# A change to a kernel

A Trainium2 kernel in raw Bass. Each change is traced through the code before it is run; then its result is given, and at the end why.

## The inputs

From the reference program:

~~~python
D_MODEL = 2048
BATCH = 1
SEQ = 256
DEPTH = 1
MIX_DIM = D_MODEL
RWKV_HEAD = 64
RWKV_DIM = MIX_DIM // 2
RWKV_HEADS = RWKV_DIM // RWKV_HEAD
RWKV_DECAY_LORA = max(32, int(round(1.8 * RWKV_DIM ** 0.5 / 32)) * 32)
RWKV_AAA_LORA = max(32, int(round(1.8 * RWKV_DIM ** 0.5 / 32)) * 32)
RWKV_MV_LORA = max(32, int(round(0.6 * RWKV_DIM ** 0.5 / 32)) * 32)
RWKV_GATE_LORA = max(32, int(round(0.6 * RWKV_DIM ** 0.8 / 32)) * 32)
RWKV_GN_EPS = RWKV_HEAD * 1e-5
RWKV_L2_EPS = 1e-12
GDN_HEAD = 128
GDN_V_DIM = MIX_DIM - RWKV_DIM
GDN_V_HEADS = GDN_V_DIM // GDN_HEAD
GDN_QK_HEADS = GDN_V_HEADS // 2
GDN_QK_DIM = GDN_QK_HEADS * GDN_HEAD
GDN_CONV = 4
GDN_CHUNK = 64
GDN_L2_EPS = 1e-6
GDN_NORM_EPS = 1e-6
D_FF = -(-8 * D_MODEL // (3 * 256)) * 256
NORM_EPS = 1e-5
N_RWKV_IN = 3 * RWKV_DIM + RWKV_DECAY_LORA + RWKV_AAA_LORA + RWKV_GATE_LORA
N_GDN_IN = 2 * GDN_QK_DIM + 2 * GDN_V_DIM + 2 * GDN_V_HEADS
N_IN = N_RWKV_IN + N_GDN_IN
N_MIXERS = 4
EPS = 1e-6
def setup_inputs(seed=0):
    out = dict(first_inputs(seed))
    for name, value in second_inputs(seed + 1).items():
        if name != "x":
            out[name + "_2"] = value
    return out
def setup_inputs(seed=0):
    import zlib
    import numpy as np
    out = dict(_drawn_inputs(seed))
    spreads = {}
    factors = {'rwkv_w_up': 25.684,
     'rwkv_a0': 2.918,
     'rwkv_k_k': 12.072,
     'rwkv_r_k': 2.847,
     'rwkv_ln_b': 5.388,
     'ffn_conv_b_2': 8.0}
    for name, (base, spread) in spreads.items():
        noise = np.random.default_rng([zlib.crc32(name.encode()), seed]).standard_normal(out[name].shape)
        drawn = base * np.exp(spread * noise) if base else spread * noise
        out[name] = __import__('jax').numpy.asarray(drawn.astype(out[name].dtype))
    for name, factor in factors.items():
        out[name] = (out[name] * factor).astype(out[name].dtype)
    return out
~~~

## The kernel

This version passes the check below. Parts that the changes do not touch are left out, as marked.

~~~python
from contextlib import ExitStack
import concourse.bass as bass
from concourse import mybir
F32 = mybir.dt.float32
F32R = mybir.dt.float32r
ALU = mybir.AluOpType
ACT = mybir.ActivationFunctionType
AX_X = mybir.AxisListType.X
P = 128
T = 256
D = 2048
KT = D // P
# ... lines 13 to 15 left out
NT = T // P
UNIT = 2048
RAW_SLOTS, HI_SLOTS = 4, 2
GROUP = 8
UG = KT // 2
# ... lines 21 to 23 left out
A_HEADS = 16
# ... lines 25 to 46 left out
COL, _c = {}, 0
for _pack in PACKS:
    for _name, _rows in _pack:
        COL[_name] = _c
        _c += _rows
VEC_COLS = _c
def build(nc, io, out):
    with ExitStack() as ctx:
        sems, counts = {}, {}
        def S(name):
            if name not in sems:
                sems[name] = ctx.enter_context(nc.semaphore(name))
            return sems[name]
        def tick(ins, name, by=1):
            ins.then_inc(S(name), by)
            counts[name] = counts.get(name, 0) + by
            return counts[name]
        def waiter(engine):
            seen = {}
            def got(name, by=1):
                seen[name] = seen.get(name, 0) + by
                engine.wait_ge(S(name), seen[name])
# ... lines 69 to 71 left out
        def at(name, shape, offset, dt=F32):
            return nc.alloc_sbuf_tensor_at(name, shape, dt, offset=offset)
# ... lines 74 to 81 left out
        ident = at("ident", [P, P], o); o += 512
        ones = at("ones", [P, P], o); o += 512
        headones = at("headones", [P, P], o); o += 512
        vec = at("vec", [P, VEC_COLS], o); o += (VEC_COLS * 4 + 63) // 64 * 64
        small = at("small", [P, 256], o); o += 1024
# ... lines 87 to 89 left out
        H = at("H", [P, 2, KT, T], h0, F32R); o += 32768
        r2 = o
# ... lines 92 to 98 left out
        assert r2 + 102192 <= masks and r2 + 90112 + 16600 <= end, (r2, masks, end)
        XIN = at("XIN", [P, NT, D], r2)
        VPACK = at("VPACK", [P, len(PACKS), P], r2 + 16384)
        NSQ = at("NSQ", [P, KT, T], r2)
        NSQ_H = at("NSQ_H", [P, KT, T], h0)
        PR = at("PR", [P, NTILES, TP], r2)
        a3 = r2 + 53056
# ... lines 106 to 122 left out
        R1 = at("R1", [P, PAIRS, P], r2 + T_R * TP * 4 + 16)
        UU = at("UU", [P, PAIRS, P], r2 + T_R * TP * 4 + 16 + 4096)
        LBR = at("LBR", [P, 16, 2, P], h0)
        LKR = at("LKR", [P, 16, 2, P], h0 + 16384)
        TT = at("TT", [P, 16, P], w0)
        TM = at("TM", [P, 16, P], w0 + 8192)
        PM = at("PM", [P, 16, P], w0 + 16384)
        LO = at("LO", [P, 16, P], w0 + 24576)
# ... lines 131 to 137 stand in the diff
        CV = at("CV", [P, 4, T], w0 + 45056)
        QC, KC, VC = QKVC[:, 0:4, :], QKVC[:, 4:8, :], QKVC[:, 8:16, :]
        QG = at("QG", [P, 8, T], a3 + 16384)
        KBE = at("KBE", [P, 16, P], a3 + 24576)
        KG = at("KG", [P, 16, P], a3 + 32768)
        U0 = at("U0", [P, 16, P], a3 + 40960)
        OG = at("OG", [P, 8, T], a3)
        WT = at("WT", [P, 16, P], a3 + 8192)
        GAM = at("GAM", [P, 16, P], r2)
        AT = at("AT", [P, 16, P], r2 + 8192)
        VB = at("VB", [P, 16, P], r2 + 16384)
# ... lines 149 to 157 left out
        COLS = at("COLS", [P, NT, P], h0 + 24576)
        GSQ = at("GSQ", [P, 8, T], a3 + 24576)
        HID = at("HID", [P, 2, FT, T], r2, F32R)
        f0 = r2 + 2 * FT * T * 4
        SG = at("SG", [P, 4, T], f0)
        HS = at("HS", [P, 4, T], f0 + 4096)
        UC = at("UC", [P, 8, T + 2], f0)
        YG = at("YG", [P, 4, T], f0 + 8256)
        YV = at("YV", [P, 4, T], f0 + 12352)
        assert f0 + 16448 <= end
# ... lines 168 to 178 stand in the diff
        ps = [ctx.enter_context(nc.psum_tensor(f"ps{i}", [P, 512], F32)) for i in range(8)]
        w_in, w_out = io["w_in"][0], io["w_out"][0]
        fox = io["fox_w_in_2"][0]
        wup2 = io["ffn_w_up_2"][0]
        U_MISC1, U_IN = 0, 4
        U_OUT = U_IN + 6 * UG
        U_FFN1 = U_OUT + 2 * UG
        U_DOWN1 = U_FFN1 + 11 * UG
        U_MISC2 = U_DOWN1 + FT
        U_FOX = U_MISC2 + 4
        U_OUT2 = U_FOX + 6 * UG
# ... lines 190 to 197 left out
        N_FOX = N_MISC2 + 8
        N_OUT2 = N_FOX + 48
        N_FFN2 = N_OUT2 + 16
# ... lines 201 to 206 left out
        bank_freed = S("bank_freed")
        tile_summed = S("tile_summed")
        FREE_UNITS, FREE_BANKS = RAW_SLOTS, 8
        def rows(w, k, c0, n):
            return w[k * P:(k + 1) * P, c0:c0 + n]
        def unit_cols(u):
            return 1536 if u < U_IN else 512 if U_MISC2 <= u < U_FOX else UNIT
# ... lines 214 to 216 left out
        def _(sp):
# ... lines 218 to 244 left out
            for n in range(NT):
                sp.dma_start(XIN[:, n, :], io["x"][0, n * P:(n + 1) * P, :]).then_inc(S(f"x_landed_{n}"), 16)
            sp.wait_ge(S("vpack_zeroed"), 1)
# ... lines 248 to 280 left out
            for part, c0 in ((0, 0), (1, N_RWKV)):
                stream(U_IN + part * 3 * UG, 3, lambda g, j, c0=c0: [
                    w_in[(2 * j + i) * P:(2 * j + i + 1) * P, bass.ds(g * 1024 + c0, 1024)] for i in range(2)])
# ... lines 284 to 296 left out
            stream_gate_up(U_FFN1, gate_up(io["ffn_w_gate"][0], io["ffn_w_up"][0], 0))
            stream_down(U_DOWN1, io["ffn_w_down"][0])
# ... lines 299 to 303 left out
            stream(U_FOX, 6, lambda g, j: [
                fox[(2 * j + i) * P:(2 * j + i + 1) * P, bass.ds(g * 1024, 1024)] for i in range(2)])
            fox_out = io["fox_w_out_2"][0]
# ... lines 307 to 309 left out
            stream_down(U_DOWN2, io["ffn_w_down_2"][0])
            for n in range(NT):
                for q in range(4):
                    sp.wait_ge(S(f"y_tokens_{n}"), q + 1)
                    sp.dma_start(out[0, n * P:(n + 1) * P, q * 512:(q + 1) * 512],
                                 OUTT[:, n, q * 512:(q + 1) * 512]).then_inc(S("y_stored"), 16)
            sp.wait_ge(S("y_stored"), 16 * 4 * NT)
        @block.gpsimd
        def _(pool):
            def sel(dst, pattern, base, mult, op=ALU.is_ge, fill=0.0):
# ... lines 320 to 325 stand in the diff
                ins = nc.gpsimd.memset(v[:, :, 288:384], 0.0)
            ins.then_inc(S("misc_zeroed"), 1)
            tick(nc.gpsimd.memset(ident[:], 0.0), "pool_step")
            tick(nc.gpsimd.memset(ones[:], 1.0), "pool_step")
            own(pool, "pool_step")
            nc.gpsimd.affine_select(out=ident[:], in_=ident[:], compare_op=ALU.not_equal, fill=1.0, base=0,
                                    pattern=[[-1, P]], channel_multiplier=1).then_inc(S("ident_made"), 1)
            for i, m in enumerate((2, 4, 8, 16, 32, 64)):
                tick(nc.gpsimd.memset(off[:, i, :], 1.0), "pool_step")
            tick(nc.gpsimd.memset(upper, 1.0), "pool_step")
            tick(nc.gpsimd.memset(upper_eq, 1.0), "pool_step")
            tick(nc.gpsimd.memset(lower1[:], 1.0), "pool_step")
            tick(nc.gpsimd.memset(chunk_go[:], 1.0), "pool_step")
            own(pool, "pool_step")
            tick(nc.gpsimd.memset(chunk_go[:].rearrange("p (c t) -> p c t", t=C)[:, :, 0:1], 0.0), "pool_step")
            for i, m in enumerate((2, 4, 8, 16, 32, 64)):
# ... lines 342 to 346 left out
            tick(nc.gpsimd.memset(small[:, 80:144], 0.0), "pool_step")
            tick(nc.gpsimd.memset(causal[:], 0.0), "pool_step")
            own(pool, "pool_step")
            tick(nc.gpsimd.memset(small[:, 95:96], 1.0), "pool_step")
            own(pool, "pool_step")
            tick(nc.gpsimd.memset(small[0:64, 126:127], 1.0), "pool_step")
            own(pool, "pool_step")
            tick(nc.gpsimd.memset(small[64:128, 127:128], 1.0), "pool_step")
            own(pool, "pool_step")
            sel(causal[:], [[-1, P]], 0, 1, fill=-1e30)
            pool.sem_inc(S("masks_made"), 1)
# ... lines 358 to 362 left out
            tick(nc.gpsimd.tensor_tensor(AR[:, :, 1, :], PR[:, T_R:T_R + PAIRS, PAD:TP], EG[:], ALU.mult), "pool_step")
            own(pool, "pool_step")
            tick(nc.gpsimd.memset(R1[:], 0.0), "pool_step")
            tick(nc.gpsimd.memset(UU[:], 0.0), "pool_step")
            own(pool, "pool_step")
            pool.sem_inc(S("r_hat_made"), 1)
# ... lines 369 to 377 left out
                    tick(nc.gpsimd.tensor_tensor(TT[:, s4, :], lt, each(off[:, 0, :]), ALU.mult), "pool_step")
                    tick(nc.gpsimd.tensor_tensor(LO[:, s4, :], lt, each(off[:, 1, :]), ALU.mult), "pool_step")
# ... lines 380 to 385 left out
                    tick(nc.gpsimd.tensor_tensor(sq[:, 0:n, :], sq[:, 0:n, :], sq[:, n:2 * n, :], ALU.add), "pool_step")
# ... lines 387 to 390 left out
        def _(act):
            A = nc.scalar.activation
            def hi(u_const, g=None, step=0):
                lv = 32 * (u_const // 4 + 1)
                uv = u_const - HI_SLOTS + 1 + FREE_UNITS
                if g is not None:
                    lv = g * (8 * step) + lv
                    uv = g * step + uv
                if g is None and u_const < 4:
                    act.wait_ge(landed[u_const], 48)
                else:
                    act.wait_ge(landed[u_const % 4], lv + 16)
                act.wait_ge(unit_used, uv)
                n = unit_cols(u_const)
                A(HIW[:, u_const % 2, 0:n], RAW[:, u_const % 4, 0:n], ACT.Copy).then_inc(hi_made, 1)
# ... lines 406 to 412 left out
            def group_phase(u0, groups, evac=None, n0=0):
                def rest(g):
                    for j in range(2, UG):
                        hi(u0 + j, g, UG)
                    hi(u0 + UG, g, UG)
                    if evac:
                        evac(g)
                    hi(u0 + UG + 1, g, UG)
                with act.Fori(0, groups) as g:
                    rest(g)
            def squares(n0, half, dst=None):
                for f in range(8 * half, 8 * half + 8):
                    act.wait_ge(bank_freed, n0 + f + 1 + FREE_BANKS)
                    A((dst or NSQ)[:, f, :], X[:, f, :], ACT.Square).then_inc(S("squared"), 1)
            def root(k):
                act.wait_ge(S("variance"), k + 1)
                A(rstd[:], rstd[:], ACT.Sqrt).then_inc(S("rooted"), 1)
            def high_parts(k):
                for e in range(8):
                    act.wait_ge(S("h_full"), 8 * HN[k] + e + 1)
                    A(H[:, 0, 2 * e:2 * e + 2, :], NSQ[:, 2 * e:2 * e + 2, :], ACT.Copy).then_inc(S("h_hi"), 1)
            def out_phase(u0, n0, k):
                for g in range(2):
                    u = u0 + g * UG
                    for j in range(2, UG + 1):
                        hi(u + j)
                    squares(n0, g)
                    if g == 1:
                        root(k)
                    hi(u + UG + 1)
                high_parts(k)
            got = waiter(act)
            for dst, src in ((WA_UP[0:64, :], io["rwkv_w_up"][0]), (WA_UP[64:128, :], io["rwkv_a_up"][0]),
# ... lines 446 to 453 stand in the diff
                A(X[:, 4 * q:4 * q + 4, 0:P], ps[q][:, :].rearrange("p (f t) -> p f t", f=4), ACT.Copy)\
                    .then_inc(S("x_tiles"), 1)
            hi(0)
            hi(1)
            act.wait_ge(S("x_tiles"), 8)
            for q in range(4):
                A(NSQ[:, 4 * q:4 * q + 4, :], X[:, 4 * q:4 * q + 4, :], ACT.Square).then_inc(S("squared"), 4)
            root(0)
            high_parts(0)
            hi(2)
            hi(3)
            hi(4)
            hi(5)
            group_phase(U_IN, 3)
            for g in (3, 4, 5):
                for j in range(2, UG + 2 if g < 5 else UG):
                    hi(U_IN + g * UG + j)
# ... lines 471 to 475 left out
                    if (g, j) == (5, 4):
                        got("kq_made")
                        A(KSQ[:], KQ[:], ACT.Square).then_inc(S("hr_sq"), 1)
            def head_root():
                got("hr_var")
                A(rstd[0:16], rstd[0:16], ACT.Sqrt).then_inc(S("hr_root"), 1)
            for name, dst, bias in (("w_lora", EG, "rwkv_w0"), ("a_lora", BH, "rwkv_a0")):
                for t in range(PAIRS):
# ... lines 484 to 486 left out
                    c = COL[bias] + t
                    ins = A(dst[:, t, :], ps[b][:, (t % 2) * T:(t % 2 + 1) * T], ACT.Sigmoid, bias=vec[:, c:c + 1])
                ins.then_inc(S(f"{name}_sigmoid"), 1)
            head_root()
            got("decay_summed")
            A(EG[:], GS[:], ACT.Exp, scale=-DECAY_RATE).then_inc(S("decay_exp"), 1)
            A(ENG[:], GS[:], ACT.Exp, scale=DECAY_RATE).then_inc(S("decay_exp"), 1)
            def heads4(b):
                return ps[b][:, :].rearrange("p (h t) -> p h t", h=4)
            def inversion(PM, beside=None):
                for lev in range(1, 6):
                    for b in range(4):
                        got("inv_p")
                        A(PM[:, 4 * b:4 * b + 4, :], heads4(2 * b), ACT.Copy).then_inc(S("inv_pm"), 1)
# ... lines 501 to 516 left out
            for n in range(NT):
                for i, dst in enumerate((VTOK, BTOK, KTOK)):
                    for hb in range(2):
                        got("tok_turned")
                        A(dst[:, 4 * hb:4 * hb + 4, :], heads4(2 * i + hb), ACT.Copy).then_inc(S("tok_made"), 1)
# ... lines 522 to 535 left out
            A(RN[:], BH[:], ACT.Square).then_inc(S("hr_sq"), 1)
# ... lines 537 to 539 left out
            A(GSQ[:], QKVC[:, 0:8, :], ACT.Square).then_inc(S("hr_sq"), 1)
            A(H[:, 0, 0:PAIRS, :], BH[:], ACT.Copy).then_inc(S("mix_hi"), 1)
# ... lines 542 to 544 left out
            A(a_log, a_log, ACT.Exp).then_inc(S("a_exp"), 1)
            got("softplus_abs")
            A(RWK[32:40, 1, :], RWK[32:40, 1, :], ACT.Exp, scale=-1.0).then_inc(S("softplus_exp"), 1)
            got("softplus_plus1")
            A(RWK[32:40, 1, :], RWK[32:40, 1, :], ACT.Ln).then_inc(S("softplus_ln"), 1)
# ... lines 550 to 552 left out
            A(k_left, COLS[:, :, 96:104], ACT.Exp).then_inc(S("cols_exp"), 1)
# ... lines 554 to 558 left out
            for n in range(NT):
                n8 = slice(8 * n, 8 * n + 8)
                got("gam_diff")
                A(GAM[:, n8, :], GAM[:, n8, :], ACT.Exp).then_inc(S("gam_exp"), 1)
# ... lines 563 to 574 left out
            for b in range(4):
                got("u0_summed")
                A(U0[:, 4 * b:4 * b + 4, :], heads4(b), ACT.Copy).then_inc(S("u0_out"), 1)
            for c in range(NCH):
                for hb in range(2):
                    got("o_summed")
                    A(OG[:, 4 * hb:4 * hb + 4, c * C:(c + 1) * C],
                      ps[4 + hb][:, 0:256].rearrange("p (h t) -> p h t", h=4), ACT.Copy).then_inc(S("o_out"), 1)
            got("o_out", 2 * NCH)
            A(GSQ[:], OG[:], ACT.Square).then_inc(S("hr_sq"), 1)
            head_root()
            got("yb_full")
            A(H[:, 0, PAIRS:KT, :], OG[:], ACT.Copy).then_inc(S("mix_hi"), 1)
            def ffn_phase(u0, evac, tail):
                for j in range(2, UG):
                    hi(u0 + j)
                with act.Fori(0, 10) as g:
                    hi(u0 + UG, g, UG)
                    evac(g)
                    for j in range(1, UG):
                        hi(u0 + UG + j, g, UG)
                        tail(g, j)
                hi(u0 + 11 * UG)
                evac(10)
                hi(u0 + 11 * UG + 1)
                for j in range(1, UG):
                    tail(10, j)
            def down(u0, n0=None, last=False):
                for half in range(2):
                    b = u0 + half * (FT // 2)
                    with act.Fori(0, 5) as i:
                        for j in range(4):
                            hi(b + 2 + j, i, 4)
                    if last and half:
                        return
                    hi(b + 22)
# ... lines 611 to 614 left out
                    hi(b + 23)
# ... lines 616 to 619 left out
            def tail_ffn1(g, j):
                if j == 1:
                    act.wait_ge(bank_freed, g * 8 + (N_FFN1 + 8 + FREE_BANKS))
                    A(HID[:, 0, bass.ds(g * 4, 4), :], HS[:], ACT.Copy).then_inc(S("hid_hi"), 1)
            hi(U_OUT)
            hi(U_OUT + 1)
            out_phase(U_OUT, N_OUT, 1)
            ffn_phase(U_FFN1, evac_ffn1, tail_ffn1)
            down(U_DOWN1, N_DOWN1)
            for f in range(KT):
                act.wait_ge(S("x_scaled"), f + 1)
                A(NSQ[:, f, :], X[:, f, :], ACT.Square).then_inc(S("squared"), 1)
            root(3)
            high_parts(3)
            hi(U_MISC2 + 2)
# ... lines 635 to 662 stand in the diff
                    if i < GROUP - 1:
                        act.wait_ge(tile_summed, g * 7 + (M_FFN2 + i + 1))
                    else:
                        act.wait_ge(unit_used, g * UG + (U_FFN2 + UG + FREE_UNITS))
                    if i == 0:
                        act.wait_ge(S("hid_made"), g + 12)
                    A(UC[:, i, 2:2 + T], ps[i][:, 0:T], ACT.Copy).then_inc(bank_freed, 1)
            def tail_ffn2(g, j):
# ... lines 671 to 673 left out
                elif j == 5:
                    act.wait_ge(S("hid_full"), g + 1)
                    A(HID[:, 0, bass.ds(g * 4, 4), :], YV[:], ACT.Copy).then_inc(S("hid_hi"), 1)
            ffn_phase(U_FFN2, evac_ffn2, tail_ffn2)
            down(U_DOWN2, last=True)
            for q in range(4):
                got("turned_a")
                A(OUTT[:, 0, q * 512:(q + 1) * 512], ps[q][:, :], ACT.Copy).then_inc(S("y_tokens_0"), 1)
        @block.vector
        def _(dve):
            V = nc.vector
            def step(ins):
                tick(ins, "dve_step")
            def settle():
                own(dve, "dve_step")
            def lo(u_const, g=None, stepu=0):
                v = u_const + 1
                dve.wait_ge(hi_made, v if g is None else g * stepu + v)
                n = unit_cols(u_const)
                V.tensor_tensor(LOW[:, u_const % 4, 0:n], RAW[:, u_const % 4, 0:n],
                                HIW[:, u_const % 2, 0:n].bitcast(F32), ALU.subtract).then_inc(lo_made, 1)
# ... lines 695 to 701 left out
            def group_phase(u0, groups, evac):
                with dve.Fori(0, groups) as g:
                    for j in range(2, UG):
                        lo(u0 + j, g, UG)
                    lo(u0 + UG, g, UG)
                    evac(g)
                    lo(u0 + UG + 1, g, UG)
# ... lines 709 to 735 left out
            c0 = 0
# ... lines 737 to 755 left out
            dve.sem_inc(bank_freed, FREE_BANKS)
# ... lines 757 to 764 left out
            for f in range(3):
                summed(0, f, U_IN, nf=3)
                V.tensor_copy(PR[:, f, PAD:TP], ps[f][:, 0:T]).then_inc(bank_freed, 6 if f == 2 else 1)
            lo(5)
            def evac_in(g):
                for f in range(GROUP):
                    summed(2, f, U_IN + UG, g)
                    V.tensor_copy(PR[:, bass.ds(g * 8 + (3 + f), 1), PAD:TP], ps[f][:, 0:T])\
                        .then_inc(bank_freed, 1)
# ... lines 774 to 799 left out
            dve.wait_ge(bank_freed, N_IN + 24 + FREE_BANKS)
# ... lines 801 to 813 left out
            def head_rsqrt(scale, eps, meanwhile=None):
                got("hr_sum")
                V.tensor_scalar(rstd[0:16], ps[0][0:16, 0:T], scale, eps, ALU.mult, ALU.add).then_inc(S("hr_var"), 1)
                if meanwhile:
                    meanwhile()
                got("hr_root")
                V.reciprocal(rstd[0:16], rstd[0:16]).then_inc(S("hr_inv"), 1)
            def pair_of(b):
                return ps[b][:, :].rearrange("p (a t) -> p a t", a=2)
# ... lines 823 to 864 left out
            dve.sem_inc(S("hats_made"), 1)
# ... lines 866 to 954 left out
            dve.sem_inc(S("y_normed"), 1)
            for t in range(PAIRS):
                cw, cb = COL["rwkv_ln_w"] + t, COL["rwkv_ln_b"] + t
# ... lines 958 to 971 left out
            dve.sem_inc(S("rows_zeroed"), 1)
# ... lines 973 to 980 left out
            dve.sem_inc(S("softplus_abs"), 1)
            step(V.tensor_scalar(RWK[g32, 0, :], RWK[g32, 0, :], 0.0, None, ALU.max))
            got("softplus_exp")
            V.tensor_scalar(RWK[g32, 1, :], RWK[g32, 1, :], 1.0, None, ALU.add).then_inc(S("softplus_plus1"), 1)
# ... lines 985 to 993 left out
            V.tensor_tensor(ROWS[96:104, :].rearrange("p (c j) -> p c j", j=C),
                            gc[:, :, C - 1:C].broadcast_to([8, NCH, C]), gc, ALU.subtract).then_inc(S("rows_made"), 1)
# ... lines 996 to 999 left out
            for q in range(4):
                got("hr_bc")
                s2 = QKVC[:, 2 * q:2 * q + 2, :]
# ... lines 1003 to 1008 left out
            V.tensor_copy(COLS[:], ps[4][:, 0:T].rearrange("p (n t) -> p n t", n=NT)).then_inc(S("cols_made"), 1)
# ... lines 1010 to 1036 left out
            for n in range(NT):
# ... lines 1038 to 1050 left out
                V.tensor_tensor(gTT[:, n8, :], gTT[:, n8, :], many(ident[:], 8), ALU.add).then_inc(S("gtt_start"), 1)
# ... lines 1052 to 1079 left out
            for q in range(4):
                got("hr_bc")
                s2 = slice(2 * q, 2 * q + 2)
# ... lines 1083 to 1090 left out
            def residual(m0, u_end, half):
                for f in range(GROUP):
                    summed(m0, f, u_end)
                    x = X[:, half * 8 + f, :]
                    V.tensor_tensor(x, x, ps[f][:, 0:T], ALU.add).then_inc(bank_freed, 1)
            def out_phase(u0, n0, m0, norm_args):
# ... lines 1097 to 1103 left out
                dve.wait_ge(bank_freed, n0 + 16 + FREE_BANKS)
# ... lines 1105 to 1119 left out
            dve.sem_inc(S("hid_made"), 1)
            def ffn_phase(u0, evac, tail):
                for j in range(2, UG):
                    lo(u0 + j)
                with dve.Fori(0, 10) as g:
                    lo(u0 + UG, g, UG)
                    evac(g)
                    for j in range(1, UG):
                        lo(u0 + UG + j, g, UG)
                        tail(g, j)
                lo(u0 + 11 * UG)
                evac(10)
                lo(u0 + 11 * UG + 1)
                for j in range(1, UG):
                    tail(10, j)
            def evac_ffn1(g):
                for i in range(4):
# ... lines 1137 to 1140 left out
                    V.tensor_tensor(HS[:, i, :], SG[:, i, :], ps[2 * i + 1][:, 0:T], ALU.mult).then_inc(bank_freed, 2)
# ... lines 1142 to 1149 left out
            dve.wait_ge(bank_freed, N_MISC2 + FREE_BANKS)
            inverse_root(2, 1e-5)
            c = COL["final_norm_w"]
            for f in range(KT):
                V.scalar_tensor_tensor(X[:, f, :], X[:, f, :], vec[:, c + f:c + f + 1], rstd[:], ALU.mult, ALU.mult)\
                    .then_inc(S("x_scaled"), 1)
            lo(U_MISC2 + 1)
            dve.wait_ge(S("x_scaled"), KT)
            norm(3, "mix_norm_2", 1e-6)
            lo(U_MISC2 + 2)
            lo(U_MISC2 + 3)
            lo(U_FOX)
            dve.wait_ge(unit_used, U_FOX + FREE_UNITS)
            V.tensor_copy(FM[:], ps[0][:, 0:T]).then_inc(bank_freed, 8)
            lo(U_FOX + 1)
            def evac_fox(g):
# ... lines 1166 to 1221 stand in the diff
                    src = CB[:, h, blk:blk + w // P, :].rearrange("p b t -> p (b t)")
                    step(V.scalar_tensor_tensor(SC[:, z, c0:c0 + w], src, FQ[:, n, h:h + 1], ps[z][:, c0:c0 + w],
                                                ALU.subtract, ALU.add))
                settle()
# ... lines 1226 to 1231 stand in the diff
                for n, c0, w in ((0, 0, P), (1, P, T)):
                    ins = V.tensor_scalar(SC[:, z, c0:c0 + w], SC[:, z, c0:c0 + w], AST[:, z, 4 + n:5 + n], None,
                                          ALU.mult)
                ins.then_inc(S("prob_normed"), 1)
            def out_lo(h):
# ... lines 1237 to 1247 stand in the diff
            def y(i):
                return (YG, YV)[i % 2][:, i // 2, :]
            def tap(g, k, i):
                c = COL[f"conv{k}"] + (i % 2) * FT + i // 2
                return vec[:, bass.ds(g * 4 + c, 1)]
            def evac_ffn2(g):
                cb = COL["ffn_conv_b_2"]
                for i in range(GROUP):
                    dve.wait_ge(bank_freed, g * 8 + (N_FFN2 + i + 1 + FREE_BANKS))
                    if i == 0:
                        dve.wait_ge(S("hid_made"), g + 12)
                    ins = V.tensor_scalar(y(i), UC[:, i, 0:T], tap(g, 0, i),
                                          vec[:, bass.ds(g * 4 + (cb + (i % 2) * FT + i // 2), 1)], ALU.mult, ALU.add)
                ins.then_inc(S("conv_step"), 1)
            def tail_ffn2(g, j):
                if j in (1, 2):
                    dve.wait_ge(S("conv_step"), g * 3 + j)
                    for i in range(GROUP):
                        ins = V.scalar_tensor_tensor(y(i), UC[:, i, j:j + T], tap(g, j, i), y(i), ALU.mult, ALU.add)
# ... lines 1267 to 1277 left out
            for q in range(4):
                got("turned_v")
                V.tensor_copy(OUTT[:, 1, q * 512:(q + 1) * 512], ps[4 + q][:, :]).then_inc(S("y_tokens_1"), 1)
        @block.tensor
        def _(pe):
            mm = nc.tensor.matmul
            def h_in(part, k):
                return H[:, part, k, :]
            def unit(u, tiles, nf, wcol, first=False, last=False, g=None, step=0, n0=None, hcol=h_in, h_wait=None):
                v = u + 1
                pe.wait_ge(lo_made, v if g is None else g * step + v)
                for kk, k in enumerate(tiles):
                    if h_wait is not None and kk == 0:
                        pe.wait_ge(*h_wait)
                    for f in range(nf):
                        if first and kk == 0:
                            bv = n0 + f + 1 - 8 + FREE_BANKS
                            pe.wait_ge(bank_freed, bv if g is None else g * 8 + bv)
# ... lines 1296 to 1311 left out
            def group_phase(u0, n0, groups, wcol=plain, k_norm=None):
                with pe.Fori(0, groups) as g:
                    for j in range(UG):
                        hw = None if k_norm is None else (S("h_made"), 8 * HN[k_norm] + j + 1)
                        unit(u0 + j, [2 * j, 2 * j + 1], GROUP, wcol, j == 0, j == UG - 1, g, UG, n0, h_wait=hw)
            def down(u0, n0, made0):
                for half in range(2):
                    b = u0 + half * (FT // 2)
                    for j in range(2):
                        unit(b + j, [2 * j, 2 * j + 1], GROUP, plain, j == 0, n0=n0 + 8 * half,
                             hcol=lambda part, k: HID[:, part, k, :], h_wait=(S("hid_made"), made0 + 10))
# ... lines 1323 to 1326 left out
                    for j in range(18, 22):
                        unit(b + j, [2 * j, 2 * j + 1], GROUP, plain, last=j == 21,
                             hcol=lambda part, k: HID[:, part, k, :], h_wait=(S("hid_made"), made0 + 11))
# ... lines 1330 to 1339 left out
            pe.sem_inc(unit_used, FREE_UNITS)
# ... lines 1341 to 1351 left out
            for i, pack in enumerate(PACKS):
# ... lines 1353 to 1355 left out
                nc.tensor.transpose(ps[i % 4][:, (i // 4) * P:(i // 4) * P + r], VPACK[0:r, i, :],
                                    ident[0:r, 0:r]).then_inc(S("vecs_turned"), 1)
# ... lines 1358 to 1366 left out
            for name, r, b0 in (("w_lora", slice(0, 64), 0), ("a_lora", slice(64, 128), 4)):
                for t in range(PAIRS):
                    pe.wait_ge(bank_freed, N_OUT - 8 + b0 + t // 2 + 1 + FREE_BANKS)
# ... lines 1370 to 1373 left out
            def head_rsqrt(src, tiles, sel, width):
                got("hr_sq")
                for f in range(tiles):
                    ins = mm(ps[0][0:16, 0:T], sel[:, 15 - f * width - (width - 1):31 - f * width - (width - 1)],
                             src[:, f, :], start=f == 0, stop=f == tiles - 1)
                ins.then_inc(S("hr_sum"), 1)
                got("hr_inv")
                for f in range(tiles):
                    n = P // width
                    for e in range(width):
                        h = f * width + e
                        ins = mm(ps[f // 2][e * n:(e + 1) * n, (f % 2) * T:(f % 2 + 1) * T],
                                 ident[0:16, h:h + 1].broadcast_to([16, n]), rstd[0:16], start=True, stop=True)
                    if f % 2:
                        ins.then_inc(S("hr_bc"), 1)
# ... lines 1389 to 1578 left out
            for c in range(NCH):
                n, r = c // 2, slice(C * (c % 2), C * (c % 2) + C)
                cc = slice(c * C, c * C + C)
# ... lines 1582 to 1605 left out
            pe.sem_inc(S("weights_place_free"), 1)
            head_rsqrt(GSQ, 8, sel1, 1)
            got("mix_made", 2)
            group_phase(U_OUT, N_OUT, 2)
            norm(1)
            group_phase(U_FFN1, N_FFN1, 11, gate_up_col, 1)
            down(U_DOWN1, N_DOWN1, 1)
            norm(2)
            norm(3, presummed=False)
            for j in range(4):
# ... lines 1616 to 1656 stand in the diff
                v0, v1 = (VT[:, n, h * P:(h + 1) * P] for n in range(NT))
                mm(ps[4 + z][:, 0:P], v0, PT[:, z, 0:P], start=True, stop=True)
# ... lines 1659 to 1669 stand in the diff
            group_phase(U_FFN2, N_FFN2, 11, gate_up_col, 4)
            down(U_DOWN2, N_DOWN2, 12)
            pe.wait_ge(bank_freed, N_END + FREE_BANKS)
            for n in range(NT):
                for q in range(4):
                    for i in range(4):
                        ins = nc.tensor.transpose(ps[4 * n + q][:, i * P:(i + 1) * P],
                                                  X[:, 4 * q + i, n * P:(n + 1) * P], ident[:])
                    ins.then_inc(S("turned_v" if n else "turned_a"), 1)
def kernel(**inputs):
# ... lines 1680 to 1683 left out
    arrays, io = {}, {}
    for name in NAMES:
        a = np.ascontiguousarray(inputs[name])
        arrays[f"in_{name}"] = a
        io[name] = nc.dram_tensor(f"in_{name}", a.shape, mybir.dt.from_np(a.dtype), kind="ExternalInput").ap()
    out = nc.dram_tensor("out_y", (1, T, D), F32, kind="ExternalOutput").ap()
    build(nc, io, out)
    return run_bass_kernel_spmd(nc, [arrays], core_ids=[0]).results[0]["out_y"]
~~~

## The check

Each version is built for the chip and then run in the instruction-level simulator with its race detector on. The run must end, and the outputs must be finite and agree with the reference within bounds. A version can fail by a data race, a semaphore race, a deadlock, NaN or inf, wrong values, a read of memory that it has not written, or a refusal by the build. The simulator fills memory that was never written with NaN and refuses most reads of bytes that still belong to an earlier tile. The race detector takes semaphore waits and drains, with what follows from them, as order. Queue order serves between TensorE's matmuls and transposes, except in the row-tile case below; on another engine it does not order a compute instruction's write after an earlier compute instruction's read, whatever the distance. It also counts as data races, when nothing orders them, two engines on one PSUM bank and 32-partition quadrant, reads included; two matmuls from different row tiles of one tiling mode into one bank and quadrant; and two Pool instructions in which different Q7 cores both read or both write the same 16 partitions, the cores being counted from each operand's start partition. A wait on an engine's compute instruction covers its earlier compute instructions. Most reads of SBUF or PSUM bytes last written under another tensor's name are refused, padding included.

## Change 1, to the kernel above

~~~diff
--- before.py
+++ after.py
@@ -131,7 +131,7 @@
         KTOK = at("KTOK", [P, PAIRS, P], w0 + 32768)
         ST = at("ST", [P, 2, PAIRS, P], w0 + 36864)
         rdecay, gdecay = small[:, 0:32], small[:, 32:64]
-        a_log, dt_bias, fox_bias = small[32:40, 64:65], small[32:40, 65:66], small[0:16, 66:67]
+        a_log, dt_bias, fox_bias = small[32:40, 64:65], small[32:40, 65:66], small[96:128, 66:67]
         sel1, sel2 = small[:, 80:111], small[:, 112:142]
         g_exp, k_left, beta_exp = (small[:, c:c + 16].rearrange("p (n h) -> p n h", n=NT) for c in (144, 160, 176))
         QKVC = PR[:, T_GQ:T_GQ + 16, PAD:TP]
@@ -168,11 +168,12 @@
         QKV = at("QKV", [P, 48, T], r2)
         FM = at("FM", [P, T], r2 + 49152)
         VT = at("VT", [P, NT, D], r2 + 50176)
-        ASQ = at("ASQ", [P, 16, T], r2 + 50176)
+        ASQ = at("ASQ", [P, 32, T], r2 + 50176)
         CB = at("CB", [P, A_HEADS, 3, P], r2 + 66560)
         SC = at("SC", [P, 2, 384], r2 + 91136)
         PT = at("PT", [P, 2, 384], r2 + 94208)
         FW = at("FW", [P, 3, T], r2 + 97280)
+        f_in = slice(96, 128)
         AST = at("AST", [P, 2, 8], r2 + 100352)
         FQ = at("FQ", [P, NT, A_HEADS], r2 + 100416)
         OUTT = at("OUTT", [P, NT, D], r2)
@@ -320,6 +321,7 @@
                 tick(nc.gpsimd.affine_select(out=dst, in_=dst, compare_op=op, fill=fill, base=base,
                                              pattern=pattern, channel_multiplier=mult), "pool_step")
                 own(pool, "pool_step")
+            nc.gpsimd.memset(fox_bias, 0.0)
             nc.gpsimd.memset(VPACK[:], 0.0).then_inc(S("vpack_zeroed"), 1)
             for j in range(4):
                 v = RAW[:, j, 0:1536].rearrange("p (k n) -> p k n", k=4)
@@ -446,8 +448,9 @@
                              (G_UP[:, 0, :], io["rwkv_g_up"][0, 0:P, :]),
                              (G_UP[0:32, 1, :], io["rwkv_g_up"][0, P:160, :])):
                 act.dma_start(dst, src).then_inc(S("loras_landed"), 16)
+            act.wait_ge(S("vpack_zeroed"), 1)
             for dst, src in ((a_log, io["gdn_A_log"][0]), (dt_bias, io["gdn_dt_bias"][0]),
-                             (fox_bias, io["fox_b_f_2"][0])):
+                             (fox_bias[16:32], io["fox_b_f_2"][0])):
                 act.dma_start(dst, src.rearrange("(h a) -> h a", a=1)).then_inc(S("smalls_landed"), 16)
             for q in range(4):
                 act.wait_ge(S("x_turned"), q + 1)
@@ -635,28 +638,42 @@
             hi(U_MISC2 + 3)
             hi(U_FOX)
             hi(U_FOX + 1)
-            group_phase(U_FOX, 6)
-            for part in range(2):
-                got("att_in")
-                A(ASQ[:], QKV[:, 16 * part:16 * part + 16, :], ACT.Square).then_inc(S("hr_sq"), 1)
-                head_root()
-            got("softplus_abs")
-            A(FW[0:16, 1, :], FW[0:16, 1, :], ACT.Exp, scale=-1.0).then_inc(S("softplus_exp"), 1)
-            got("softplus_plus1")
-            A(FW[0:16, 1, :], FW[0:16, 1, :], ACT.Ln).then_inc(S("softplus_ln"), 1)
-            for b in range(0, 8, 2):
+            group_phase(U_FOX, 4)
+            for g in (4, 5):
+                for j in range(2, UG + 2):
+                    hi(U_FOX + g * UG + j)
+                    if (g, j) == (4, 3):
+                        got("softplus_abs")
+                        A(FW[f_in, 1, :], FW[f_in, 1, :], ACT.Exp, scale=-1.0).then_inc(S("softplus_exp"), 1)
+                    if (g, j) == (4, 5):
+                        got("softplus_plus1")
+                        A(FW[f_in, 1, :], FW[f_in, 1, :], ACT.Ln).then_inc(S("softplus_ln"), 1)
+                    if g == 5 and j < UG:
+                        for q in range({2: 0, 3: 2, 4: 4, 5: 5, 6: 6, 7: 7}[j], {2: 2, 3: 4, 4: 5, 5: 6, 6: 7, 7: 8}[j]):
+                            if q == 0:
+                                act.wait_ge(bank_freed, N_FOX + 32 + FREE_BANKS)
+                            ins = A(ASQ[:, 4 * q:4 * q + 4, :], QKV[:, 4 * q:4 * q + 4, :], ACT.Square)
+                            if q == 7:
+                                ins.then_inc(S("hr_sq"), 1)
+            got("hr_var")
+            A(FW[0:16, 0:2, :], FW[0:16, 0:2, :], ACT.Sqrt).then_inc(S("hr_root"), 1)
+            for i in range(8):
                 got("turned_a")
-                A(VT[:, b // 4, (b % 4) * 512:(b % 4 + 1) * 512], ps[b][:, :], ACT.Copy).then_inc(S("vt_made_a"), 1)
-            for h in range(A_HEADS):
+                A(VT[:, i // 4, (i % 4) * 512:(i % 4 + 1) * 512], ps[1 + (8 + i) % 7][:, :], ACT.Copy)\
+                    .then_inc(S("vt_made"), 1)
+            for h in range(A_HEADS + 2):
                 z = h % 2
-                for n, c0, w in ((0, 0, P), (1, P, T)):
-                    got("score_max")
-                    A(SC[:, z, c0:c0 + w], SC[:, z, c0:c0 + w], ACT.Exp, bias=AST[:, z, n:n + 1],
-                      accum_out=AST[:, z, 2 + n:3 + n]).then_inc(S("prob_made"), 1)
-                got("pt_turned")
-                A(PT[:, z, :], ps[2 + z][:, 0:384], ACT.Copy).then_inc(S("pt_made"), 1)
-                got("att_summed")
-                A(H[:, 0, h, :], ps[4 + z][:, 0:T], ACT.Copy).then_inc(S("att_hi"), 1)
+                if h < A_HEADS:
+                    for n, c0, w in ((0, 0, P), (1, P, T)):
+                        got("score_max")
+                        A(SC[:, z, c0:c0 + w], SC[:, z, c0:c0 + w], ACT.Exp, bias=AST[:, z, n:n + 1],
+                          accum_out=AST[:, z, 2 + n:3 + n]).then_inc(S("prob_made"), 1)
+                if 0 < h <= A_HEADS:
+                    got("pt_turned")
+                    A(PT[:, 1 - z, :], ps[3 - z][:, 0:384], ACT.Copy).then_inc(S("pt_made"), 1)
+                if h > 1:
+                    got("att_summed")
+                    A(H[:, 0, h - 2, :], ps[4 + z][:, 0:T], ACT.Copy).then_inc(S("att_hi"), 1)
             out_phase(U_OUT2, N_OUT2, 4)
             def evac_ffn2(g):
                 for i in range(GROUP):
@@ -1166,56 +1183,60 @@
                 for f in range(GROUP):
                     summed(M_FOX, f, U_FOX + UG, g)
                     V.tensor_copy(QKV[:, bass.ds(g * 8 + f, 1), :], ps[f][:, 0:T]).then_inc(bank_freed, 1)
-            group_phase(U_FOX, 6, evac_fox)
-            dve.wait_ge(bank_freed, N_OUT2 + FREE_BANKS)
-            dve.sem_inc(S("att_in"), 1)
-            got("f_rows")
-            f16 = slice(0, 16)
-            step(V.tensor_scalar(FW[f16, 0, :], ps[7][f16, 0:T], fox_bias, -1.0, ALU.add, ALU.mult))
-            settle()
-            step(V.tensor_scalar(FW[f16, 1, :], FW[f16, 0, :], -1.0, None, ALU.mult))
-            settle()
-            step(V.tensor_tensor(FW[f16, 1, :], FW[f16, 1, :], FW[f16, 0, :], ALU.max))
-            step(V.tensor_scalar(FW[f16, 2, :], FW[f16, 0, :], 0.0, None, ALU.max))
-            settle()
-            for part, gain in enumerate(("fox_q_gain_2", "fox_k_gain_2")):
-                c = COL[gain]
-                head_rsqrt(1.0 / P, 1e-6)
-                for q in range(8):
-                    got("hr_bc")
-                    s2 = QKV[:, 16 * part + 2 * q:16 * part + 2 * q + 2, :]
-                    step(V.scalar_tensor_tensor(s2, s2, vec[:, c:c + 1], pair_of(q), ALU.mult, ALU.mult))
-                settle()
-                if part == 0:
-                    step(V.tensor_scalar(QKV[:, 0:16, :], QKV[:, 0:16, :], float(P) ** -0.5, None, ALU.mult))
-                    settle()
-                    dve.sem_inc(S("att_in"), 1)
-                    dve.sem_inc(S("softplus_abs"), 1)
-            dve.sem_inc(S("qk_normed"), 1)
-            got("softplus_exp")
-            V.tensor_scalar(FW[f16, 1, :], FW[f16, 1, :], 1.0, None, ALU.add).then_inc(S("softplus_plus1"), 1)
-            got("softplus_ln")
-            step(V.tensor_tensor(FW[f16, 0, :], FW[f16, 1, :], FW[f16, 2, :], ALU.add))
-            settle()
-            step(V.memset(FW[f16, 1, :], 1.0))
-            settle()
-            V.tensor_tensor_scan(FW[f16, 2, :], FW[f16, 1, :], FW[f16, 0, :], 0.0, ALU.mult, ALU.add)\
-                .then_inc(S("forget_summed"), 1)
-            for b in range(1, 8, 2):
-                got("turned_v")
-                V.tensor_copy(VT[:, b // 4, (b % 4) * 512:(b % 4 + 1) * 512], ps[b][:, :]).then_inc(S("vt_made_v"), 1)
+            group_phase(U_FOX, 4, evac_fox)
+            for g in (4, 5):
+                for j in range(2, UG + 2):
+                    lo(U_FOX + g * UG + j)
+                    if j == UG:
+                        evac_fox(g)
+                    if (g, j) == (4, 2):
+                        step(V.tensor_scalar(FW[f_in, 0, :], FM[f_in, :], fox_bias, -1.0, ALU.add, ALU.mult))
+                        settle()
+                        step(V.tensor_scalar(FW[f_in, 1, :], FW[f_in, 0, :], -1.0, None, ALU.mult))
+                        settle()
+                        V.tensor_tensor(FW[f_in, 1, :], FW[f_in, 1, :], FW[f_in, 0, :], ALU.max)\
+                            .then_inc(S("softplus_abs"), 1)
+                        step(V.tensor_scalar(FW[f_in, 2, :], FW[f_in, 0, :], 0.0, None, ALU.max))
+                    if (g, j) == (4, 4):
+                        got("softplus_exp")
+                        V.tensor_scalar(FW[f_in, 1, :], FW[f_in, 1, :], 1.0, None, ALU.add)\
+                            .then_inc(S("softplus_plus1"), 1)
+                    if (g, j) == (4, 6):
+                        got("softplus_ln")
+                        step(V.tensor_tensor(FW[f_in, 0, :], FW[f_in, 1, :], FW[f_in, 2, :], ALU.add))
+                        settle()
+                        step(V.memset(FW[f_in, 1, :], 1.0))
+                        settle()
+                        V.tensor_tensor_scan(FW[f_in, 2, :], FW[f_in, 1, :], FW[f_in, 0, :], 0.0, ALU.mult, ALU.add)\
+                            .then_inc(S("forget_summed"), 1)
+            got("hr_sum")
+            got("forget_summed")
+            step(V.tensor_scalar(FW[0:16, 0, :], ps[0][0:16, 0:T], P * 1e-6, None, ALU.add))
+            V.tensor_scalar(FW[0:16, 1, :], ps[0][0:16, T:2 * T], 1.0 / P, 1e-6, ALU.mult, ALU.add)\
+                .then_inc(S("hr_var"), 1)
             got("forget_cols")
-            V.tensor_copy(FQ[:], ps[0][:, 0:32].rearrange("p (n h) -> p n h", n=NT)).then_inc(S("forget_cols_out"), 1)
-            for q in range(8):
+            V.tensor_copy(FQ[:], ps[7][:, 0:64].rearrange("p (n h) -> p n h", n=NT)[:, :, 16:32])\
+                .then_inc(S("forget_cols_out"), 1)
+            for i in range(8):
                 got("forget_rows")
-                rows2 = ps[q][:, :].rearrange("p (h n t) -> p h n t", h=2, n=2)
-                cb = CB[:, 2 * q:2 * q + 2, :, :]
+                rows2 = ps[1 + i % 7][:, :].rearrange("p (h n t) -> p h n t", h=2, n=2)
+                cb = CB[:, 2 * i:2 * i + 2, :, :]
                 V.tensor_tensor(cb[:, :, 0, :], rows2[:, :, 0, :], many(causal[:], 2), ALU.add)
                 V.tensor_copy(cb[:, :, 1, :], rows2[:, :, 0, :])
                 V.tensor_tensor(cb[:, :, 2, :], rows2[:, :, 1, :], many(causal[:], 2), ALU.add)\
                     .then_inc(S("bias_made"), 1)
+                if i == 2:
+                    got("hr_root")
+                    V.reciprocal(FW[0:16, 0:2, :], FW[0:16, 0:2, :]).then_inc(S("hr_inv"), 1)
+            for part, gain in enumerate(("fox_q_gain_2", "fox_k_gain_2")):
+                c = COL[gain]
+                for q in range(8):
+                    got("hr_bc")
+                    s2 = QKV[:, 16 * part + 2 * q:16 * part + 2 * q + 2, :]
+                    V.scalar_tensor_tensor(s2, s2, vec[:, c:c + 1], pair_of(q), ALU.mult, ALU.mult)\
+                        .then_inc(S("qk_normed"), 1)
             got("bias_made", 8)
-            def probs(h):
+            def biased(h):
                 z = h % 2
                 got("scores_made")
                 for n, c0, w, blk in ((0, 0, P, 0), (1, P, T, 1)):
@@ -1226,6 +1247,8 @@
                 for n, c0, w in ((0, 0, P), (1, P, T)):
                     V.tensor_reduce(AST[:, z, n:n + 1], SC[:, z, c0:c0 + w], AX_X, ALU.max, negate=True)\
                         .then_inc(S("score_max"), 1)
+            def normalised(h):
+                z = h % 2
                 got("prob_made", 2)
                 step(V.reciprocal(AST[:, z, 4:6], AST[:, z, 2:4]))
                 settle()
@@ -1237,11 +1260,13 @@
                 got("att_hi")
                 V.tensor_tensor(H[:, 1, h, :], ps[4 + h % 2][:, 0:T], H[:, 0, h, :].bitcast(F32), ALU.subtract)\
                     .then_inc(S("att_made"), 1)
-            for h in range(A_HEADS):
-                probs(h)
-                if h:
-                    out_lo(h - 1)
-            out_lo(A_HEADS - 1)
+            for h in range(A_HEADS + 3):
+                if h < A_HEADS:
+                    biased(h)
+                if 0 < h <= A_HEADS:
+                    normalised(h - 1)
+                if h > 2:
+                    out_lo(h - 3)
             out_phase(U_OUT2, N_OUT2, M_OUT2, (4, "ffn_norm_2", 1e-6))
             step(V.memset(UC[:, :, 0:2], 0.0))
             settle()
@@ -1616,41 +1641,58 @@
                 unit(U_MISC2 + j, [4 * j + i for i in range(4)], 1, lambda kk, f: kk * P, j == 0, j == 3,
                      n0=N_MISC2, h_wait=(S("h_made"), 8 * HN[3] + 2 * j + 2))
             group_phase(U_FOX, N_FOX, 6)
-            got("att_in")
-            mm(ps[7][0:16, 0:T], ident[:, 112:128], FM[:], start=True, stop=True).then_inc(S("f_rows"), 1)
-            head_rsqrt(ASQ, 16, sel1, 1)
-            head_rsqrt(ASQ, 16, sel1, 1)
-            got("qk_normed")
-            for b in range(8):
-                for i in range(4):
-                    ins = nc.tensor.transpose(ps[b][:, i * P:(i + 1) * P],
-                                              QKV[:, 32 + (b % 4) * 4 + i, (b // 4) * P:(b // 4 + 1) * P], ident[:])
-                ins.then_inc(S("turned_v" if b % 2 else "turned_a"), 1)
+            got("hr_sq")
+            pe.wait_ge(bank_freed, N_OUT2 + FREE_BANKS)
+            for part in range(2):
+                for h in range(A_HEADS):
+                    ins = mm(ps[0][0:16, part * T:(part + 1) * T], sel1[:, 15 - h:31 - h], ASQ[:, 16 * part + h, :],
+                             start=h == 0, stop=h == A_HEADS - 1)
+            ins.then_inc(S("hr_sum"), 1)
             got("forget_summed")
-            got("vt_made_a", 4)
             for n in range(NT):
-                ins = nc.tensor.transpose(ps[0][:, n * 16:(n + 1) * 16], FW[0:16, 2, n * P:(n + 1) * P],
-                                          ident[0:16, 0:16])
+                ins = nc.tensor.transpose(ps[7][:, n * 32:(n + 1) * 32], FW[f_in, 2, n * P:(n + 1) * P],
+                                          ident[f_in, f_in])
             ins.then_inc(S("forget_cols"), 1)
-            got("vt_made_v", 4)
-            got("forget_cols_out")
-            for h in range(A_HEADS):
-                ins = mm(ps[h // 2][:, (h % 2) * T:(h % 2 + 1) * T], ident[0:16, h:h + 1].broadcast_to([16, P]),
-                         FW[0:16, 2, :], start=True, stop=True)
-                if h % 2:
-                    ins.then_inc(S("forget_rows"), 1)
-            got("bias_made", 8)
+            for i in range(8):
+                if i == 6:
+                    got("forget_cols_out")
+                if i == 7:
+                    got("bias_made")
+                for e in range(2):
+                    r = 112 + 2 * i + e
+                    ins = mm(ps[1 + i % 7][:, e * T:(e + 1) * T], ident[f_in, r:r + 1].broadcast_to([32, P]),
+                             FW[f_in, 2, :], start=True, stop=True)
+                ins.then_inc(S("forget_rows"), 1)
+            for i in range(8):
+                got("bias_made" if i < 7 else "vt_made")
+                for e in range(4):
+                    ins = nc.tensor.transpose(ps[1 + (8 + i) % 7][:, e * P:(e + 1) * P],
+                                              QKV[:, 32 + (i % 4) * 4 + e, (i // 4) * P:(i // 4 + 1) * P], ident[:])
+                ins.then_inc(S("turned_a"), 1)
+            got("hr_inv")
+            got("vt_made", 7)
+            for part in range(2):
+                for h in range(A_HEADS):
+                    if part and h % 2 == 0:
+                        got("qk_normed")
+                    ins = mm(ps[h // 2][:, (h % 2) * T:(h % 2 + 1) * T], ident[0:16, h:h + 1].broadcast_to([16, P]),
+                             FW[0:16, part, :], start=True, stop=True)
+                    if h % 2:
+                        ins.then_inc(S("hr_bc"), 1)
+            got("qk_normed", 8)
             def scores(h):
                 z = h % 2
                 mm(ps[z][:, 0:P], QKV[:, h, 0:P], QKV[:, 16 + h, 0:P], start=True, stop=True)
                 mm(ps[z][:, P:3 * P], QKV[:, h, P:T], QKV[:, 16 + h, :], start=True, stop=True)\
                     .then_inc(S("scores_made"), 1)
-            def mix(h):
+            def turn(h):
                 z = h % 2
                 got("prob_normed")
                 for i in range(3):
                     ins = nc.tensor.transpose(ps[2 + z][:, i * P:(i + 1) * P], SC[:, z, i * P:(i + 1) * P], ident[:])
                 ins.then_inc(S("pt_turned"), 1)
+            def mix(h):
+                z = h % 2
                 got("pt_made")
                 if h >= 2:
                     got("att_made")
@@ -1659,11 +1701,13 @@
                 mm(ps[4 + z][:, P:T], v0, PT[:, z, P:2 * P], start=True, stop=False)
                 mm(ps[4 + z][:, P:T], v1, PT[:, z, 2 * P:3 * P], start=False, stop=True)\
                     .then_inc(S("att_summed"), 1)
-            for h in range(A_HEADS):
-                scores(h)
-                if h:
-                    mix(h - 1)
-            mix(A_HEADS - 1)
+            for h in range(A_HEADS + 2):
+                if h < A_HEADS:
+                    scores(h)
+                if 0 < h <= A_HEADS:
+                    turn(h - 1)
+                if h > 1:
+                    mix(h - 2)
             got("att_made", 2)
             group_phase(U_OUT2, N_OUT2, 2)
             norm(4)
~~~

### Trace

1. Hunks in order.
- `fox_bias` moves to `small[96:128, 66:67]`.
- `ASQ` grows to 32 tiles; `f_in` = partitions 96-127.
- Pool: new `memset(fox_bias, 0.0)` ahead of the `VPACK` memset.
- ACT: waits `vpack_zeroed`, DMA into `fox_bias[16:32]`.
- ACT fox phase: groups 4, 5 unrolled, softplus and squares interleaved, one Sqrt, eight `VT` copies, head loop pipelined.
- DVE: forget chain moved into group 4, reads `FM`; `FW[0:16, 0:2]` holds inverse roots; `FQ` from ps[7]; `CB` from ps[1 + i % 7]; head loop pipelined.
- PE: sums into ps[0], forget transposes into ps[7], row broadcasts, V transposes, `hr_bc` matmuls, `turn`/`mix` split.

2. `fox_bias`. The wait on `vpack_zeroed` covers the earlier Pool memset, so the DMA to partitions 112-127 follows it. The two memsets run back to back with no wait. The first starts at partition 96 with 32 partitions: counted from its start, cores 0 and 1 write partitions 96-111 and 112-127. The `VPACK` memset starts at 0: cores 6 and 7 write those partitions. The check counts "two Pool instructions in which different Q7 cores both read or both write the same 16 partitions". Both are writes, nothing orders them. The tensors differ, which raises the question whether different bytes count. The passing code has `memset(small[0:64, 126:127])`, `own`, `memset(small[64:128, 127:128])`, `own`, `sel(causal...)`: the offset-start memset is fenced on both sides although the columns and tensors are disjoint, while several memsets starting at partition 0 run unfenced. That fits a rule by partitions, not bytes. The new memset has no `own` or tick after it. This is a data race at the first two Pool instructions, on every schedule.

3. Space and names. `ASQ` spans r2+50176 to r2+82944, over `VT` (to 66560) and half of `CB`, ending short of `SC` at 91136. `ASQ` is read by the sum matmuls (`hr_sum`). DVE writes `CB` after `got("hr_sum")`; ACT writes `VT` after `turned_a`, later on PE than the sums. Each name is written before it is read. `FM` is fully written by the `tensor_copy` from ps[0]; the DVE read at (4,2) comes after many waits on `hi_made` and `tile_summed`, the latter following PE's wait on `bank_freed` for that copy. `summed` itself is left out.

4. Forget chain. At (4,2) the max instruction increments `softplus_abs`; the next writes `FW[f_in,2]`, reading slot 0, settled earlier. ACT Exp at (4,3), DVE add at (4,4), ACT Ln at (4,5), DVE at (4,6). The (4,6) add reads slot 2, written after the `softplus_abs` instruction; `softplus_plus1` came from a later DVE instruction and ACT's Ln waited on it, so `softplus_ln` covers it. Deadlock? ACT at (4,3) needs DVE past lo(j=2), which needs hi(j=2), already issued; the alternation holds through (4,6). Inputs all start at quadrant 3. Rows 96-111 carry finite junk with bias 0, unused. The old selector took rows 112-127, matching `r = 112 + 2*i + e` and columns 16:32.

5. Squares. `bank_freed >= N_FOX+32+8` means groups 0-3 evacuated, tiles 0-31 of `QKV`. DVE evacuates group 3 inside its loop, so at (5,2) the wait is meetable. q runs 0,1 | 2,3 | 4 | 5 | 6 | 7; one `hr_sq` increment, one PE `got`. The old code had two of each; both sides changed together.

6. Sums. PE waits `bank_freed >= N_OUT2+8`, all banks free. Part 1's `start` clears bank 0's bits after part 0 has finished, leaving its data. Q root: 1/sqrt(sum + P·eps) equals P^-0.5 / sqrt(mean+eps), which absorbs the removed scaling. `hr_var` on the second instruction covers the first. `forget_summed` has one increment, with PE and DVE each waiting for 1.

7. Row tiles. The forget transposes and broadcasts use rows 96-127 into banks 7 and 1-7; the sums use bank 0. Banks for i = 0..7: 1,2,3,4,5,6,7,1. i=6 waits `forget_cols_out` (ps[7] read); i=7 takes `bias_made` 1 (bank 1 read). All these share one row tile. DVE reads bank 0 quadrant 0 while PE writes others.

8. V transposes. Banks 1+(8+i)%7: 2,3,4,5,6,7,1,2. Waits `bias_made` 2..8 for i = 0..6: value 2 frees bank 2, value 7 bank 7, value 8 bank 1 (second use). i=7 waits `vt_made` 1, freeing bank 2. DVE's i == 2 stop for `hr_root` needs ACT's Sqrt, which precedes its `VT` copies and needs only `hr_var`. No cycle. Then `vt_made` total 8 and `hr_inv` precede the `hr_bc` matmuls; bank 0's DVE reads precede the reciprocal.

9. Normalising. Part 1, h = 0,2,..14 waits `qk_normed` 1..8, freeing bank h//2; the final wait reaches 16. Waits on monotone counts from one engine; sixteen `hr_bc` on both sides.

10. Head pipeline. scores(2) overwrites ps[0], read by biased(0): turn(0) was issued earlier behind `prob_normed` 1, later on DVE than biased(0). Closed. biased(2) writes `SC[0]`, read by turn(0): `scores_made` 3 comes from a PE instruction after turn(0). turn(2) writes ps[2], copied by ACT for head 0: mix(0) waited `pt_made` 1 earlier. ACT's `PT[0]` write for head 2 follows `pt_turned` 3, after mix(0) on PE. mix(2) in trip 4 needs `att_made` 1, out_lo(0) in DVE trip 3, needing `att_hi` 1 from ACT trip 2, needing mix(0) in PE trip 2. DVE trip 3 first needs scores(3), issued after mix(0), and `prob_made` of head 2 from ACT trip 2. No cycle. `AST[z,0:2]` rewrite in biased(2) follows normalised(0)'s `prob_made` wait; the accumulator rewrite follows `score_max`, later on DVE than the reciprocal. `AST[z,4:6]` rewrite follows a `settle` in biased. Final `got("att_made", 2)` gives 14+2 = 16.

11. Weighing. The attention rework closes at every place traced. The one open fault is step 2: a Pool memset starting at partition 96 directly followed by a full-partition memset, with different cores writing the same 16 partitions and no wait. It is met at the start of the run. The residual doubt is whether the detector needs overlapping bytes. The forecast is a data race.

Verdict before the run: it fails with a data race (chance of passing: 14 in 100).

### Result

The version failed with a data race.

~~~text
RaceCondition: Serialization hazard (Pool instruction with Q7 core 0 writing SBUF partitions 96-111 then Pool instruction with Q7 core 6 writing SBUF partitions 96-111): the earlier instruction is Pool instruction #5 and engine Pool is only synchronized with Pool instructions through #4 when the current instruction issues; two Q7 cores both reading, or both writing, the same 16 SBUF partitions at the same time can corrupt data and hang the Pool engine (seen on trn2 hardware). Make the Pool engine wait for the earlier instruction's completion before it issues the current one.
Earlier instruction:
I-1374 :  PL Memset out=[dt.float32@small_57_set+24642:[[256, 32], [1, 1]]] mode=Const constant=0 
Current instruction:
I-1375 :  PL Memset out=[dt.float32@VPACK_66_set:[[896, 128], [1, 896]]] mode=Const constant=0  update:S[vpack_zeroed]++1
~~~

## Trying a fix

Step 2 found this. `I-1374`, Pool instruction #5, is the `fox_bias` memset, with core 0 on partitions 96-111; `I-1375`, the `VPACK` memset, puts core 6 there. Pool is synchronized only through #4. The repair needs a completion wait between them.

~~~diff
--- before.py
+++ after.py
@@ -322,5 +322,6 @@
                                              pattern=pattern, channel_multiplier=mult), "pool_step")
                 own(pool, "pool_step")
-            nc.gpsimd.memset(fox_bias, 0.0)
+            tick(nc.gpsimd.memset(fox_bias, 0.0), "pool_step")
+            own(pool, "pool_step")
             nc.gpsimd.memset(VPACK[:], 0.0).then_inc(S("vpack_zeroed"), 1)
             for j in range(4):
~~~

The tick makes the `fox_bias` memset signal its completion, and `own` holds Pool until that signal arrives, before the `VPACK` memset issues. The memset needs nothing from another engine, so the wait can be met. Later `own` calls read the running count, which now includes the extra tick. The main risk is a second fault in the reworked attention, hidden because the run stopped at its start; the waits recounted there close, which favours a pass. Chance of passing: 77 in 100.

The patched version passed the check.

The run confirms that the wait closes the hazard and that the reworked attention passes in the simulator; the patched version was not run on a chip. The patch cures the fault and keeps the whole change. It gives up only the back-to-back issue of the two memsets. The forecast's account of `own`, a wait that reads a running count, is a guess at a body left out. No other printed place needs mending.

## Why change 1 failed

The rule comes from the check: two Pool instructions may not have different Q7 cores both reading, or both writing, the same 16 partitions unordered, cores being counted from each operand's start partition. The Trainium skill, "GPSIMD Engine Reference", says that consecutive Pool instructions are no barrier between cores. Before the change `fox_bias` was `small[0:16, 66:67]`, and the printed code filled it by a DMA alone, so no `fox_bias` memset stood ahead of the `VPACK` one.

The message says this can corrupt data and hang Pool, seen on trn2. On a chip: not run.

The trace in hindsight. The forecast was right, and step 2 decided it. One figure in step 3 is false: `ASQ` ends at r2+82944, which is 16384 bytes into the 24576 that `CB` takes per partition, so it lies over two thirds of `CB` and not half; the order given in that step does not depend on the figure. Step 2 also calls the pair the first two Pool instructions. That holds for the printed program alone: the message numbers the first memset #5, with Pool already synchronized through #4. The result settles the doubt left in steps 2 and 11: the detector needs no overlapping bytes, since the pair is `small` and `VPACK`. The patched version keeps the semaphores and banks of the attention rework, so its pass agrees with the outcome of steps 3 to 10, in the simulator only. Step 3's order for the `FM` read rested on `summed`, which is left out, and step 2 took `own` as a wait on `pool_step` without its printed body.

To carry over. When a change adds or moves a Pool instruction, count the Q7 cores from the start partition of each operand. Compare its writes with the writes, and its reads with the reads, of the Pool instructions that no wait separates from it, whatever tensor they name. Where different cores meet on the same 16 partitions, a completion wait or an explicit drain must stand between the two.
